# Modulation stage: each 512-column chunk split over the four 32-partition column groups of the PE array, with bias, norm gains and output rows stored in the same quartered layout

A Trainium2 kernel in raw Bass, reviewed for correctness before it was run.

## The reference

~~~python
import jax, jax.numpy as jnp
from jax import lax
import numpy as np
D_MODEL = 1024
BATCH = 1
SEQ = 1024
DEPTH = 1
DEC_BATCH = 8
DEC_SEQ = 16
PAST_LEN = 256
CHUNK = 64
MIX_WIDTH = D_MODEL
POOL_WIDTH = MIX_WIDTH // 2
POOL_GROUPS = 4
POOL_GROUP_DIM = POOL_WIDTH // POOL_GROUPS
POOL_WINDOWS = (2, 4, 8, 16)
POOL_HIST = max(POOL_WINDOWS) - 1
GMLP_WIDTH = MIX_WIDTH - POOL_WIDTH
GMLP_HEADS = 4
GMLP_HEAD_DIM = GMLP_WIDTH // GMLP_HEADS
GMLP_CHUNK = 128
PEER_HEADS = 8
PEER_NKEYS = 128
PEER_EXPERTS = PEER_NKEYS * PEER_NKEYS
PEER_TOPK = 16
PEER_DKEY = 256
PEER_DHALF = PEER_DKEY // 2
PEER_BLOCK = 256
N_MOD = 6
EPS = 1e-6
kernel_name = "hybrid_pool_gmlp_peer_stream_step"
def rmsnorm(x, g):
    xf = x.astype(jnp.float32)
    y = xf * lax.rsqrt(jnp.mean(xf * xf, axis=-1, keepdims=True) + EPS)
    return (y * g.astype(jnp.float32)).astype(x.dtype)
def modulate(h, shift, scale):
    return h * (1 + scale[:, None, :]) + shift[:, None, :]
def pool_mixer(p, hist, pos0, pool_w, pool_scale):
    B, T, _ = p.shape
    padded = jnp.concatenate([hist, p], axis=1).astype(jnp.float32)
    csum = jnp.cumsum(padded, axis=1)
    csum = jnp.concatenate([jnp.zeros_like(csum[:, :1]), csum], axis=1)
    end = csum[:, POOL_HIST + 1:]
    pos = pos0 + jnp.arange(T)
    means = []
    for g, w in enumerate(POOL_WINDOWS):
        sl = slice(g * POOL_GROUP_DIM, (g + 1) * POOL_GROUP_DIM)
        start = csum[:, POOL_HIST + 1 - w:POOL_HIST + 1 - w + T, sl]
        cnt = jnp.minimum(pos + 1, w).astype(jnp.float32)[None, :, None]
        means.append((end[..., sl] - start) / cnt)
    diff = jnp.concatenate(means, axis=-1) - p.astype(jnp.float32)
    diff = diff.reshape(B, T, POOL_GROUPS, POOL_GROUP_DIM).astype(p.dtype)
    out = jnp.einsum('btgc,gcd->btgd', diff, pool_w).reshape(B, T, POOL_WIDTH)
    return out * pool_scale
def gmlp_mixer(u, v, norm_g, ws, bs):
    B, T, _ = v.shape
    vn = rmsnorm(v.reshape(B, T, GMLP_HEADS, GMLP_HEAD_DIM), norm_g.reshape(GMLP_HEADS, GMLP_HEAD_DIM))
    n_chunk = -(-T // GMLP_CHUNK)
    pad = n_chunk * GMLP_CHUNK - T
    vp = jnp.pad(vn, ((0, 0), (0, pad), (0, 0), (0, 0))).reshape(B, n_chunk, GMLP_CHUNK, GMLP_HEADS, GMLP_HEAD_DIM)
    mask = jnp.tril(jnp.ones((GMLP_CHUNK, GMLP_CHUNK), dtype=bool))
    wm = jnp.where(mask[None], ws, jnp.zeros_like(ws))
    s = jnp.einsum('hij,bnjhc->bnihc', wm, vp) + bs.T[None, None, :, :, None]
    s = s.reshape(B, n_chunk * GMLP_CHUNK, GMLP_HEADS, GMLP_HEAD_DIM)[:, :T].reshape(B, T, GMLP_WIDTH)
    return u * s, vn.reshape(B, T, GMLP_WIDTH)
def peer_retrieve(h, wq, keys):
    N = h.shape[0]
    q = (h @ wq).reshape(N, PEER_HEADS, 2, PEER_DHALF).astype(jnp.float32)
    s = jnp.einsum('nhpc,hpkc->nhpk', q, keys.astype(jnp.float32))
    sv, si = lax.top_k(s, PEER_TOPK)
    comb = sv[:, :, 0, :, None] + sv[:, :, 1, None, :]
    cv, ci = lax.top_k(comb.reshape(N, PEER_HEADS, PEER_TOPK * PEER_TOPK), PEER_TOPK)
    i1 = jnp.take_along_axis(si[:, :, 0], ci // PEER_TOPK, axis=-1)
    i2 = jnp.take_along_axis(si[:, :, 1], ci % PEER_TOPK, axis=-1)
    expert = i1 * PEER_NKEYS + i2
    gate = jax.nn.softmax(cv, axis=-1)
    return expert, gate
def peer_apply(h, expert, gate, u_tab, v_tab):
    N, D = h.shape
    blk = min(PEER_BLOCK, N)
    nb = -(-N // blk)
    pad = nb * blk - N
    hp = jnp.pad(h, ((0, pad), (0, 0))).reshape(nb, blk, D)
    ep = jnp.pad(expert, ((0, pad), (0, 0), (0, 0))).reshape(nb, blk, PEER_HEADS, PEER_TOPK)
    gp = jnp.pad(gate.astype(h.dtype), ((0, pad), (0, 0), (0, 0))).reshape(nb, blk, PEER_HEADS, PEER_TOPK)
    def one(args):
        hb, eb, gb = args
        ub = jnp.take(u_tab, eb, axis=0)
        vb = jnp.take(v_tab, eb, axis=0)
        a = jax.nn.gelu(jnp.einsum('nd,nhkd->nhk', hb, ub), approximate=False)
        return jnp.einsum('nhk,nhkd->nd', gb * a, vb)
    out = lax.map(one, (hp, ep, gp))
    return out.reshape(nb * blk, D)[:N]
def block(x, c, pool_hist, pos0, w_ada, b_ada, g1, w_in, pool_w, pool_scale,
          gmlp_g, gmlp_ws, gmlp_bs, w_out, g2, peer_wq, peer_keys, peer_u, peer_v):
    B, T, D = x.shape
    mod = (jax.nn.silu(c) @ w_ada + b_ada).reshape(B, N_MOD, D)
    shift1, scale1, gate1, shift2, scale2, gate2 = (mod[:, i] for i in range(N_MOD))
    h = modulate(rmsnorm(x, g1), shift1, scale1)
    z = h @ w_in
    p = z[..., :POOL_WIDTH]
    u = jax.nn.gelu(z[..., POOL_WIDTH:POOL_WIDTH + GMLP_WIDTH], approximate=False)
    v = jax.nn.gelu(z[..., POOL_WIDTH + GMLP_WIDTH:], approximate=False)
    pool_out = pool_mixer(p, pool_hist, pos0, pool_w, pool_scale)
    gm_out, vn = gmlp_mixer(u, v, gmlp_g, gmlp_ws, gmlp_bs)
    mix = jnp.concatenate([pool_out, gm_out], axis=-1) @ w_out
    x = x + gate1[:, None, :] * mix
    h2 = modulate(rmsnorm(x, g2), shift2, scale2).reshape(B * T, D)
    expert, gate = peer_retrieve(h2, peer_wq, peer_keys)
    ff = peer_apply(h2, expert, gate, peer_u, peer_v).reshape(B, T, D)
    x = x + gate2[:, None, :] * ff
    new_hist = jnp.concatenate([pool_hist, p], axis=1)[:, -POOL_HIST:]
    return x, new_hist, vn
def setup_inputs(seed: int = 0) -> dict:
    key = jax.random.key(seed)
    ks = jax.random.split(key, 24)
    f32 = jnp.float32
    nrm = lambda k, shape, s: (jax.random.normal(k, shape, f32) * s).astype(f32)
    D = D_MODEL
    return {
        "x_prompt": nrm(ks[0], (BATCH, SEQ, D), 1.0),
        "x_sample": nrm(ks[1], (DEC_BATCH, DEC_SEQ, D), 1.0),
        "cache_pool": nrm(ks[2], (DEPTH, DEC_BATCH, POOL_HIST, POOL_WIDTH), 1.0),
        "c_prompt": nrm(ks[3], (BATCH, D), 1.0),
        "c_sample": nrm(ks[4], (DEC_BATCH, D), 1.0),
        "w_ada": nrm(ks[5], (DEPTH, D, N_MOD * D), 0.5 * D ** -0.5),
        "b_ada": nrm(ks[6], (DEPTH, N_MOD * D), 0.01),
        "g_norm1": 1.0 + nrm(ks[7], (DEPTH, D), 0.02),
        "w_in": nrm(ks[8], (DEPTH, D, POOL_WIDTH + 2 * GMLP_WIDTH), D ** -0.5),
        "pool_w": nrm(ks[9], (DEPTH, POOL_GROUPS, POOL_GROUP_DIM, POOL_GROUP_DIM), POOL_GROUP_DIM ** -0.5),
        "pool_scale": 1.0 + nrm(ks[10], (DEPTH, POOL_WIDTH), 0.02),
        "gmlp_norm_g": 1.0 + nrm(ks[11], (DEPTH, GMLP_WIDTH), 0.02),
        "gmlp_ws": nrm(ks[12], (DEPTH, GMLP_HEADS, GMLP_CHUNK, GMLP_CHUNK), GMLP_CHUNK ** -0.5),
        "gmlp_bs": nrm(ks[13], (DEPTH, GMLP_HEADS, GMLP_CHUNK), 0.02),
        "w_out": nrm(ks[14], (DEPTH, MIX_WIDTH, D), MIX_WIDTH ** -0.5),
        "g_norm2": 1.0 + nrm(ks[15], (DEPTH, D), 0.02),
        "peer_wq": nrm(ks[16], (DEPTH, D, PEER_HEADS * PEER_DKEY), D ** -0.5),
        "peer_keys": nrm(ks[17], (DEPTH, PEER_HEADS, 2, PEER_NKEYS, PEER_DHALF), PEER_DHALF ** -0.5),
        "peer_u": nrm(ks[18], (DEPTH, PEER_EXPERTS, D), D ** -0.5),
        "peer_v": nrm(ks[19], (DEPTH, PEER_EXPERTS, D), PEER_HEADS ** -0.5),
        "g_final": 1.0 + nrm(ks[20], (D,), 0.02),
    }
def reference(x_prompt, x_sample, cache_pool, c_prompt, c_sample, w_ada, b_ada, g_norm1, w_in,
              pool_w, pool_scale, gmlp_norm_g, gmlp_ws, gmlp_bs, w_out, g_norm2, peer_wq,
              peer_keys, peer_u, peer_v, g_final):
    xp, xs = x_prompt, x_sample
    pool_prompt_new, pool_sample_new, gmlp_v_sample_new = [], [], []
    for l in range(DEPTH):
        weights = (w_ada[l], b_ada[l], g_norm1[l], w_in[l], pool_w[l], pool_scale[l],
                   gmlp_norm_g[l], gmlp_ws[l], gmlp_bs[l], w_out[l], g_norm2[l],
                   peer_wq[l], peer_keys[l], peer_u[l], peer_v[l])
        hist0 = jnp.zeros((xp.shape[0], POOL_HIST, POOL_WIDTH), xp.dtype)
        xp, hp, _ = block(xp, c_prompt, hist0, 0, *weights)
        xs, hs, vs = block(xs, c_sample, cache_pool[l], PAST_LEN, *weights)
        pool_prompt_new.append(hp)
        pool_sample_new.append(hs)
        gmlp_v_sample_new.append(vs)
    y_prompt = rmsnorm(xp, g_final)
    y_sample = rmsnorm(xs, g_final)
    return (y_prompt, y_sample, jnp.stack(pool_prompt_new), jnp.stack(pool_sample_new), jnp.stack(gmlp_v_sample_new))
_drawn_inputs = setup_inputs
def setup_inputs(seed=0):
    import zlib
    import numpy as np
    out = dict(_drawn_inputs(seed))
    spreads = {}
    factors = {'b_ada': 4.083,
     'g_norm1': 2.884,
     'pool_scale': 8.0,
     'gmlp_norm_g': 7.663,
     'gmlp_bs': 22.408,
     'g_norm2': 24.644,
     'g_final': 8.916}
    for name, (base, spread) in spreads.items():
        noise = np.random.default_rng([zlib.crc32(name.encode()), seed]).standard_normal(out[name].shape)
        drawn = base * np.exp(spread * noise) if base else spread * noise
        out[name] = __import__('jax').numpy.asarray(drawn.astype(out[name].dtype))
    for name, factor in factors.items():
        out[name] = (out[name] * factor).astype(out[name].dtype)
    return out
~~~

## The kernel before

This version passed the check below.

Parts that the change does not touch are left out, as marked.

~~~python
import concourse.bass as bass
from concourse import mybir
from contextlib import ExitStack
F32 = mybir.dt.float32
F32R = mybir.dt.float32r
BF16 = mybir.dt.bfloat16
U32 = mybir.dt.uint32
ALU = mybir.AluOpType
ACT = mybir.ActivationFunctionType
AX = mybir.AxisListType
P = 128
D = 1024
KD = D // P
HALF = 512
PROMPT_TILES = 8
TILES = 9
PICKED = 4
MIXED = PICKED - 1
DENSE = TILES - PICKED
STREAMS, STEP = 8, 16
HIST = 15
ZW = 1536
GROUPS = 4
HEADS = 8
TOPK = 16
NKEYS = 128
BLOCK = 64
BLOCKS = DENSE * P // BLOCK
BATCH = 8
NEG = -3.0e38
EPS = 1e-6
MODS = 6
SHIFT1, SCALE1, GATE1, SHIFT2, SCALE2, GATE2 = range(MODS)
SHARED = KD * ZW
WQ_SHARED = SHARED // (KD * HALF)
class Order:
    def __init__(self, eng, sem):
        self.eng, self.sem, self.base, self.n = eng, sem, 0, 0
    def loop(self, base):
        self.base, self.n = base, 0
    def mark(self, ins):
        ins.then_inc(self.sem, 1)
        self.n += 1
    def settle(self):
        self.eng.wait_ge(self.sem, self.base + self.n)
    def then(self, ins):
        self.mark(ins)
        self.settle()
def sems(nc, stage, names):
    made = {n: nc.alloc_semaphore(name=f"{stage}_{n}") for n in names.split()}
    return type("Sems", (), made)
def input_weights(shared):
    return shared[:, :].rearrange("p (k n) -> p k n", k=KD)
def query_weights(shared, b):
    return shared[:, b * KD * HALF:(b + 1) * KD * HALF].rearrange("p (k n) -> p k n", k=KD)
def expert_memory(shared):
    ff = shared[:, 0:DENSE * D].rearrange("p (t d) -> p t d", t=DENSE)
    u0, u1, row = (shared[:, (DENSE + n) * D:(DENSE + n + 1) * D] for n in range(3))
    rows = [shared[:, (DENSE + 3 + n) * D:(DENSE + 4 + n) * D] for n in range(4)]
    return ff, [u0, u1], row, rows
def wait(eng, sem, value):
    if not isinstance(value, int) or value > 0:
        eng.wait_ge(sem, value)
def sbuf(nc, ctx, name, shape, dtype=F32):
    return ctx.enter_context(nc.sbuf_tensor(name, shape, dtype))
def psum(nc, ctx, name, shape, dtype=F32):
    return ctx.enter_context(nc.psum_tensor(name, shape, dtype))
def modulation(nc, ctx, c_prompt, c_sample, w_ada, b_ada, g1, g2, ident_in, w_in, shared, mod_rows):
    S = sems(nc, "mod", "c_in ident bias norm_g silu cT_ps cT w0 w1 w2 rows_ps rows scaled stored w_in")
    NC = 1 + STREAMS
    CHUNKS = MODS * D // HALF
    w_in_sb = input_weights(shared)
    with ExitStack() as mem:
        c_rows = sbuf(nc, mem, "c_rows", [NC, D])
        c_silu = sbuf(nc, mem, "c_silu", [NC, D])
        cT = sbuf(nc, mem, "cT", [P, KD, 16])
        ident = sbuf(nc, mem, "ident_a", [P, P])
        bias = sbuf(nc, mem, "bias", [NC, MODS * D])
        norm_g = sbuf(nc, mem, "norm_g", [NC, 2, D])
        w = [sbuf(nc, mem, f"w_ada{s}", [P, KD, HALF]) for s in range(3)]
        rows = sbuf(nc, mem, "mod_rows_sb", [NC, MODS, D])
        cT_ps = psum(nc, mem, "cT_ps", [P, KD, 16])
        rows_ps = [psum(nc, mem, f"rows_ps{s}", [NC, HALF]) for s in range(2)]
        w_loaded = [S.w0, S.w1, S.w2]
        w_view = w_ada.rearrange("(k p) n -> p k n", p=P)
        block = mem.enter_context(nc.Block())
        @block.sync
        def _(sp):
            sp.dma_start(c_rows[0:1, :], c_prompt).then_inc(S.c_in, 16)
            sp.dma_start(c_rows[1:NC, :], c_sample).then_inc(S.c_in, 16)
            sp.dma_start(ident[:, :], ident_in).then_inc(S.ident, 16)
            for c in range(CHUNKS):
                if c >= 3:
                    sp.wait_ge(S.rows_ps, c - 2)
                sp.dma_start(w[c % 3][:, :, :], w_view[:, :, c * HALF:(c + 1) * HALF]).then_inc(w_loaded[c % 3], 16)
                if c == 0:
                    sp.dma_start(bias[:, :], b_ada.partition_broadcast(NC)).then_inc(S.bias, 16)
                    sp.dma_start(norm_g[:, 0, :], g1.partition_broadcast(NC)).then_inc(S.norm_g, 16)
                    sp.dma_start(norm_g[:, 1, :], g2.partition_broadcast(NC)).then_inc(S.norm_g, 16)
                if c >= CHUNKS - KD:
                    k = c - (CHUNKS - KD)
                    sp.dma_start(w_in_sb[:, k, :], w_in[k * P:(k + 1) * P, :]).then_inc(S.w_in, 16)
            sp.wait_ge(S.w_in, 16 * KD)
        @block.scalar
        def _(act):
            act.wait_ge(S.c_in, 32)
            nc.scalar.activation(c_silu[:, :], c_rows[:, :], ACT.Silu).then_inc(S.silu, 1)
            for m in range(MODS):
                if m in (SCALE1, SCALE2):
                    act.wait_ge(S.scaled, 2 * (m // 3) + 2)
                else:
                    act.wait_ge(S.rows, 2 * m + 2)
                act.dma_start(mod_rows[:, m, :], rows[:, m, :]).then_inc(S.stored, 16)
            act.wait_ge(S.stored, 16 * MODS)
        @block.vector
        def _(dve):
            dve.wait_ge(S.cT_ps, 1)
            nc.vector.tensor_copy(cT[:, :, 0:NC], cT_ps[:, :, 0:NC]).then_inc(S.cT, 1)
            dve.wait_ge(S.bias, 16)
            dve.wait_ge(S.norm_g, 32)
            for c in range(CHUNKS):
                m, half = c // 2, slice(c % 2 * HALF, (c % 2 + 1) * HALF)
                dve.wait_ge(S.rows_ps, c + 1)
                nc.vector.tensor_tensor(rows[:, m, half], rows_ps[c % 2][:, :], bias[:, c * HALF:(c + 1) * HALF],
                                        ALU.add).then_inc(S.rows, 1)
                if m in (SCALE1, SCALE2):
                    dve.wait_ge(S.rows, c + 1)
                    nc.vector.scalar_tensor_tensor(out=rows[:, m, half], in0=rows[:, m, half], scalar=1.0,
                                                   in1=norm_g[:, m // 3, half], op0=ALU.add, op1=ALU.mult)\
                        .then_inc(S.scaled, 1)
        @block.tensor
        def _(pe):
            pe.wait_ge(S.ident, 16)
            pe.wait_ge(S.silu, 1)
            for k in range(KD):
                last = nc.tensor.transpose(cT_ps[:, k, 0:NC], c_silu[:, k * P:(k + 1) * P], ident[0:NC, 0:NC])
            last.then_inc(S.cT_ps, 1)
            pe.wait_ge(S.cT, 1)
            for c in range(CHUNKS):
                pe.wait_ge(w_loaded[c % 3], (c // 3 + 1) * 16)
                if c >= 2:
                    pe.wait_ge(S.rows, c - 1)
                for k in range(KD):
                    last = nc.tensor.matmul(rows_ps[c % 2][:, :], cT[:, k, 0:NC], w[c % 3][:, k, :],
                                            start=k == 0, stop=k == KD - 1)
                last.then_inc(S.rows_ps, 1)
class Tile:
    def __init__(self, j, offset=0):
        self.j, self.offset = j, offset
        self.n = j * 2 + offset
        self.half = j + offset // 2
        self.s = offset % 2
        known = isinstance(j, int)
        self.first = known and self.n == 0
        self.last = self.sample = known and self.n == TILES - 1
    def after(self, k):
        return Tile(self.j, self.offset + k)
def mixing(nc, ctx, x_prompt, x_sample, cache_pool, pool_w, pool_scale, gmlp_g, gmlp_ws, gmlp_bs, w_out, wq,
           ident_in, bands_in, shared, mod_rows, x1_rows, h2_rows, h2T_tiles, pool_prompt_out, pool_sample_out,
           v_sample_out):
    S = sems(nc, "mix", "passed consts early mods_in mods_sample w_out_in x0 x1 r0 r1 ws_ps ws_sb wm bs_rep zero "
                             "sumsq mean rstd h_scaled h hT_ps hT z_ps zp zu zv v_squared v_summed vmean vrstd "
                             "v_scaled vn diff diffT pool pool_mixed gmlp_ps s_biased gmlp_mixed mix mix_read "
                             "x1_ready sumsq2 mean2 rstd2 h2_scaled h2 h2T_ps h2T x1_out0 x1_out1 h2_out h2T_out outs wq")
    x_loaded, r_loaded = [S.x0, S.x1], [S.r0, S.r1]
    w_in_sb = input_weights(shared)
    x1_stored = [S.x1_out0, S.x1_out1]
    with ExitStack() as mem:
        w_out_sb = sbuf(nc, mem, "w_out_sb", [P, KD, D])
        mods = sbuf(nc, mem, "mods", [P, 2, 5, D])
        ident = sbuf(nc, mem, "ident_b", [P, P])
        bands = sbuf(nc, mem, "bands", [P, 5, GROUPS, P])
        BAND_FIRST, BAND_NEXT, BAND_SAMPLE, BAND_BEFORE, BAND_HIST = range(5)
        hist = sbuf(nc, mem, "hist", [STREAMS * HIST, HALF])
        pool_w_sb = sbuf(nc, mem, "pool_w_sb", [P, GROUPS, P])
        pool_scale_sb = sbuf(nc, mem, "pool_scale_sb", [P, GROUPS])
        gmlp_g_sb = sbuf(nc, mem, "gmlp_g_sb", [P, HALF])
        ws = sbuf(nc, mem, "ws", [P, 2, GROUPS, P])
        wmT = sbuf(nc, mem, "wmT", [P, 2, GROUPS, P])
        bs = sbuf(nc, mem, "bs", [P, 2, GROUPS, P])
        power = sbuf(nc, mem, "power", [P, GROUPS])
        x = [sbuf(nc, mem, f"x_in{s}", [P, D]) for s in range(2)]
        squares = sbuf(nc, mem, "squares", [P, D], BF16)
        squares2 = sbuf(nc, mem, "squares2", [P, D], BF16)
        sumsq = sbuf(nc, mem, "sumsq", [P, 1])
        mean = sbuf(nc, mem, "mean", [P, 1])
        rstd = sbuf(nc, mem, "rstd", [P, 1])
        sumsq2 = sbuf(nc, mem, "sumsq2", [P, 1])
        mean2 = sbuf(nc, mem, "mean2", [P, 1])
        rstd2 = sbuf(nc, mem, "rstd2", [P, 1])
        h = sbuf(nc, mem, "h", [P, D])
        hT = sbuf(nc, mem, "hT", [P, KD, P])
        p = [sbuf(nc, mem, f"p{s}", [P, HALF]) for s in range(2)]
        uT = sbuf(nc, mem, "uT", [P, GROUPS, P])
        v = sbuf(nc, mem, "v", [P, GROUPS, P])
# ... lines 196 to 204 left out
        h2T = sbuf(nc, mem, "h2T_b", [P, KD, P])
        t_ps = psum(nc, mem, "t_ps", [P, KD, P])
        z_ps = psum(nc, mem, "z_ps", [P, 3, HALF])
        mix_ps = psum(nc, mem, "mix_ps", [P, 2, HALF])
        diff_ps = psum(nc, mem, "diff_ps", [P, GROUPS, P])
        sT_ps = mix_ps[:, 0, :].rearrange("p (g t) -> p g t", g=GROUPS)
        pool_ps = mix_ps[:, 1, :].rearrange("p (g t) -> p g t", g=GROUPS)
        EARLY = 16 * (2 + STREAMS)
        CONSTS = 16 * 6
# ... lines 214 to 223 left out
        def _(sp):
# ... lines 225 to 235 left out
            sp.dma_start(mods[:, 0, 0:2, :].rearrange("p m n -> p (m n)"),
                         mod_rows[0, 0:2, :].rearrange("m n -> (m n)").partition_broadcast(P)).then_inc(S.mods_in, 16)
            sp.dma_start(ident[:, :], ident_in).then_inc(S.early, 16)
            sp.dma_start(ws[:, 0, :, :], gmlp_ws.rearrange("h i j -> i h j")).then_inc(S.early, 16)
            sp.wait_ge(S.zero, 1)
            for b in range(STREAMS):
                span = slice(b * STEP, (b + 1) * STEP)
                sp.dma_start(ws[span, 1, :, span], gmlp_ws[:, 0:STEP, 0:STEP].rearrange("h i j -> i h j"))\
                    .then_inc(S.early, 16)
            sp.dma_start(x[1][:, :], src(Tile(0, 1))).then_inc(x_loaded[1], 16)
            c = S.consts
            sp.dma_start(bs[:, 0, :, :].rearrange("p h i -> p (h i)"),
                         gmlp_bs.rearrange("h i -> (h i)").partition_broadcast(P)).then_inc(c, 16)
            sp.dma_start(gmlp_g_sb[:, :], gmlp_g.partition_broadcast(P)).then_inc(c, 16)
            sp.dma_start(pool_w_sb[:, :, :], pool_w.rearrange("g c d -> c g d")).then_inc(c, 16)
            sp.dma_start(pool_scale_sb[:, :], pool_scale.rearrange("(g c) -> c g", g=GROUPS),
# ... lines 252 to 255 left out
            sp.dma_start(mods[:, 0, 2:5, :].rearrange("p m n -> p (m n)"),
                         mod_rows[0, 2:5, :].rearrange("m n -> (m n)").partition_broadcast(P)).then_inc(S.w_out_in, 16)
            sp.dma_start(x1[0][:, :], src(Tile(0))).then_inc(r_loaded[0], 16)
            sp.dma_start(x1[1][:, :], src(Tile(0, 1))).then_inc(r_loaded[1], 16)
            for b in range(STREAMS):
                sp.dma_start(mods[b * STEP:(b + 1) * STEP, 1, :, :].rearrange("p m n -> p (m n)"),
                             mod_rows[1 + b, 0:5, :].rearrange("m n -> (m n)").partition_broadcast(STEP))\
                    .then_inc(S.mods_sample, 16)
            def period(t):
# ... lines 265 to 274 left out
            for b in range(WQ_SHARED):
                sp.dma_start(query_weights(shared, b),
                             wq[:, b * HALF:(b + 1) * HALF].rearrange("(k p) n -> p k n", p=P)).then_inc(S.wq, 16)
            sp.wait_ge(S.vn, TILES)
            sp.dma_start(v_sample_out.rearrange("l b t c -> (l b t) c"), v[:, :, :].rearrange("p g c -> p (g c)"))\
# ... lines 280 to 283 left out
        def _(pool):
            pool.memset(ws[:, 1, :, :], 0.0).then_inc(S.zero, 1)
            pool.memset(power[:, :], -0.5).then_inc(S.zero, 1)
            pool.wait_ge(S.zero, 2)
            def root(t):
                pool.wait_ge(S.mean, t.n + 1)
# ... lines 290 to 337 left out
        def _(act):
# ... lines 339 to 348 left out
            def copy_hT(t):
                act.wait_ge(S.hT_ps, t.n + 1)
                wait(act, S.z_ps, t.n * 3)
                for half in (slice(0, 4), slice(4, 8)):
                    nc.scalar.activation(hT[:, half, :], t_ps[:, half, :], ACT.Copy).then_inc(S.hT, 1)
            def copy_h2T(t):
                act.wait_ge(S.h2T_ps, t.n + 1)
                wait(act, S.h2T_out, t.n * 16)
                for half in (slice(0, 4), slice(4, 8)):
                    nc.scalar.activation(h2T[:, half, :], t_ps[:, half, :], ACT.Copy).then_inc(S.h2T, 1)
            def take_p(t):
# ... lines 360 to 396 left out
        def _(dve):
            def norm_x(t):
                kind = int(t.sample)
                dve.wait_ge(S.sumsq, t.n + 1)
                nc.vector.tensor_scalar(mean[:, :], sumsq[:, :], 1.0 / D, EPS, ALU.mult, ALU.add).then_inc(S.mean, 1)
                dve.wait_ge(S.rstd, t.n + 1)
                wait(dve, S.hT_ps, t.n)
                nc.vector.scalar_tensor_tensor(out=h[:, :], in0=x[t.s][:, :], scalar=rstd[:, :],
                                               in1=mods[:, kind, SCALE1, :], op0=ALU.mult, op1=ALU.mult)\
                    .then_inc(S.h_scaled, 1)
                dve.wait_ge(S.h_scaled, t.n + 1)
                nc.vector.tensor_tensor(h[:, :], h[:, :], mods[:, kind, SHIFT1, :], ALU.add).then_inc(S.h, 1)
            def mean_x1(t):
                dve.wait_ge(S.sumsq2, t.n + 1)
                nc.vector.tensor_scalar(mean2[:, :], sumsq2[:, :], 1.0 / D, EPS, ALU.mult, ALU.add)\
                    .then_inc(S.mean2, 1)
            def norm_x1(t):
# ... lines 414 to 417 left out
                nc.vector.scalar_tensor_tensor(out=h2[:, :], in0=x1[t.s][:, :], scalar=rstd2[:, :],
                                               in1=mods[:, kind, SCALE2, :], op0=ALU.mult, op1=ALU.mult)\
                    .then_inc(S.h2_scaled, 1)
                dve.wait_ge(S.h2_scaled, t.n + 1)
                nc.vector.tensor_tensor(h2[:, :], h2[:, :], mods[:, kind, SHIFT2, :], ALU.add).then_inc(S.h2, 1)
            def norm_v(t):
                dve.wait_ge(S.zv, t.n + 1)
                nc.vector.tensor_tensor(vsq[:, :, :], v[:, :, :], v[:, :, :], ALU.mult).then_inc(S.v_squared, 1)
                dve.wait_ge(S.v_squared, t.n + 1)
                nc.vector.tensor_reduce(vsum[:, :], vsq[:, :, :], AX.X, ALU.add).then_inc(S.v_summed, 1)
                dve.wait_ge(S.v_summed, t.n + 1)
                nc.vector.tensor_scalar(vsum[:, :], vsum[:, :], 1.0 / P, EPS, ALU.mult, ALU.add).then_inc(S.vmean, 1)
                dve.wait_ge(S.vrstd, t.n + 1)
                nc.vector.tensor_tensor(v[:, :, :], v[:, :, :], vrstd[:, :].rearrange("p (g c) -> p g c", c=1)
                                        .to_broadcast([P, GROUPS, P]), ALU.mult).then_inc(S.v_scaled, 1)
                dve.wait_ge(S.v_scaled, t.n + 1)
                nc.vector.tensor_tensor(v[:, :, :], v[:, :, :],
                                        gmlp_g_sb[:, :].rearrange("p (g c) -> p g c", g=GROUPS), ALU.mult)\
                    .then_inc(S.vn, 1)
            def mix_gmlp(t):
                dve.wait_ge(S.gmlp_ps, t.n + 1)
                nc.vector.tensor_tensor(sT[:, :, :], sT_ps, bs[:, int(t.sample), :, :], ALU.add)\
                    .then_inc(S.s_biased, 1)
                dve.wait_ge(S.s_biased, t.n + 1)
                dve.wait_ge(S.zu, t.n + 1)
                nc.vector.tensor_tensor(mixT[:, 4:8, :], uT[:, :, :], sT[:, :, :], ALU.mult).then_inc(S.gmlp_mixed, 1)
            def mix_pool(t):
                dve.wait_ge(S.pool, t.n + 1)
                nc.vector.tensor_tensor(mixT[:, 0:4, :], pool_ps, pool_scale_sb[:, :]
                                        .rearrange("p (g c) -> p g c", c=1).to_broadcast([P, GROUPS, P]), ALU.mult)\
                    .then_inc(S.pool_mixed, 1)
            def add_mix(t):
                dve.wait_ge(S.mix, t.n + 1)
                nc.vector.tensor_tensor(gated[:, :], mix_ps[:, :, :].rearrange("p a n -> p (a n)"),
                                        mods[:, int(t.sample), GATE1, :], ALU.mult).then_inc(S.mix_read, 1)
                dve.wait_ge(S.mix_read, t.n + 1)
                dve.wait_ge(r_loaded[t.s], (t.half + 1) * 16)
                nc.vector.tensor_tensor(x1[t.s][:, :], x1[t.s][:, :], gated[:, :], ALU.add).then_inc(S.x1_ready, 1)
            def period(t):
                if not t.first:
# ... lines 458 to 487 left out
            norm_x1(Tile(0, TILES - 1))
        @block.tensor
        def _(pe):
            def transpose_h(t):
# ... lines 492 to 494 left out
                for k in range(KD):
                    last = nc.tensor.transpose(t_ps[:, k, :], h[:, k * P:(k + 1) * P], ident[:, :])
                last.then_inc(S.hT_ps, 1)
            def project(t, b):
# ... lines 499 to 501 left out
                for k in range(KD):
                    if b != 1:
                        last = nc.tensor.matmul(z_ps[:, b, :], hT[:, k, :], w_in_sb[:, k, b * HALF:(b + 1) * HALF],
                                                start=k == 0, stop=k == KD - 1)
                if b == 1:
                    for g in range(GROUPS):
                        chan = slice(HALF + g * P, HALF + (g + 1) * P)
                        for k in range(KD):
                            last = nc.tensor.matmul(z_ps[:, 1, g * P:(g + 1) * P], w_in_sb[:, k, chan], hT[:, k, :],
                                                    start=k == 0, stop=k == KD - 1)
                last.then_inc(S.z_ps, 1)
            def difference(t):
# ... lines 514 to 520 left out
                for g in range(GROUPS):
                    chan = slice(g * P, (g + 1) * P)
                    last = nc.tensor.matmul(diff_ps[:, g, :], p[t.s][:, chan], bands[:, now, g, :],
                                            start=True, stop=t.first)
                    if not t.first:
                        last = nc.tensor.matmul(diff_ps[:, g, :], rows[:, chan], before[:, g, :],
                                                start=False, stop=True)
                last.then_inc(S.diff, 1)
            def mix_tokens(t):
                pe.wait_ge(S.vn, t.n + 1)
                wait(pe, S.mix_read, t.n)
                for g in range(GROUPS):
                    last = nc.tensor.matmul(sT_ps[:, g, :], v[:, g, :], wmT[:, int(t.sample), g, :],
                                            start=True, stop=True)
                last.then_inc(S.gmlp_ps, 1)
            def mix_channels(t):
                pe.wait_ge(S.diffT, t.n + 1)
                for g in range(GROUPS):
                    last = nc.tensor.matmul(pool_ps[:, g, :], pool_w_sb[:, g, :], diffT[:, g, :],
                                            start=True, stop=True)
                last.then_inc(S.pool, 1)
            def transpose_h2(t):
# ... lines 543 to 549 left out
                for k in range(KD):
                    last = nc.tensor.transpose(t_ps[:, k, :], h2[:, k * P:(k + 1) * P], ident[:, :])
                last.then_inc(S.h2T_ps, 1)
            def project_out(t):
                pe.wait_ge(S.gmlp_mixed, t.n + 1)
                pe.wait_ge(S.pool_mixed, t.n + 1)
                for b in range(2):
                    for k in range(KD):
                        last = nc.tensor.matmul(mix_ps[:, b, :], mixT[:, k, :], w_out_sb[:, k, b * HALF:(b + 1) * HALF],
                                                start=k == 0, stop=k == KD - 1)
                last.then_inc(S.mix, 1)
# ... lines 561 to 576 left out
            for kind in range(2):
                for g in range(GROUPS):
                    last = nc.tensor.transpose(z_ps[:, kind, g * P:(g + 1) * P], ws[:, kind, g, :], ident[:, :])
            last.then_inc(S.ws_ps, 1)
            transpose_h(Tile(0))
# ... lines 582 to 589 left out
def routing(nc, ctx, wq, keys, u_table, v_table, ident_in, shared, h2_rows, h2T_tiles, gate_blocks, picks):
    S = sems(nc, "route", "passed consts wq experts_in iota h2 keys_ps keysT q_ps q qT_ps qT scores "
# ... lines 592 to 594 left out
    HP = HEADS * 2
    WIDE, NARROW = 4, 12
    NW = WIDE * TOPK
    SUMS = NW + NARROW * 4
    with ExitStack() as mem:
        wq_sb = [query_weights(shared, b) for b in range(WQ_SHARED)] + \
                [sbuf(nc, mem, "wq_sb", [P, KD, HALF])[:, :, :]]
        keysT = sbuf(nc, mem, "keysT", [P, HP, NKEYS])
        ident = sbuf(nc, mem, "ident_c", [P, P])
        h2T = sbuf(nc, mem, "h2T", [P, KD, P])
        q = sbuf(nc, mem, "q", [P, 4, P])
# ... lines 606 to 629 left out
        iota_keys = sbuf(nc, mem, "iota_keys", [P, NKEYS, BATCH], BF16)
        s_ps = psum(nc, mem, "s_ps", [P, HP, NKEYS])
        q_ps = psum(nc, mem, "q_ps", [P, HALF])
        x_ps = psum(nc, mem, "x_ps", [P, 4, P])
        place_ps = psum(nc, mem, "place_ps", [P, 2, 4, NKEYS])
        stored = [S.out0, S.out1]
        ids, idsT, gatesT, acts = picks
        fetched = dense[0][:, :, :].rearrange("p (n i) j -> p n (i j)", n=8)
        token_row = dense[1][:, 0:D // BLOCK, :].rearrange("p i j -> p (i j)")
        row_loaded = [S.u0, S.u1, S.u2, S.u3, S.u4, S.u5, S.u6, S.u7]
        SLOTS = HEADS * TOPK
        BATCHES = P // BATCH
# ... lines 642 to 660 left out
        def _(sp):
            sp.dma_start(work.rearrange("k (n c) -> k n c", n=HP), keys.rearrange("h s k c -> k (h s) c"))\
                .then_inc(S.consts, 16)
            sp.dma_start(ident[:, :], ident_in).then_inc(S.consts, 16)
            sp.dma_start(h2T[:, :, :].rearrange("p k t -> p (k t)"), h2T_tiles[0, :, :]).then_inc(S.h2, 16)
            sp.dma_start(token_row, h2_rows[0, :, :]).then_inc(S.row_in, 16)
            sp.dma_start(wq_sb[3], wq[:, 3 * HALF:4 * HALF].rearrange("(k p) n -> p k n", p=P)).then_inc(S.wq, 16)
            def load_h2(t):
                sp.wait_ge(S.q_ps, t * 4)
                sp.dma_start(h2T[:, :, :].rearrange("p k t -> p (k t)"),
                             h2T_tiles[bass.ds(t, 1), :, :].rearrange("a p d -> p (a d)")).then_inc(S.h2, 16)
            def store(d):
                for half in range(2):
                    sp.wait_ge(S.placed, d * 32 + 2 + 16 * (half + 1))
                    sp.dma_start(gate_blocks[bass.ds(d * 2 + half, 1), :, :, :].rearrange("a p i j -> p (a i j)"),
                                 dense[half][:, :, :].rearrange("p i j -> p (i j)")).then_inc(stored[half], 16)
            for t in range(1, TILES - 1):
                load_h2(t)
# ... lines 679 to 690 left out
            for half in range(2):
                sp.wait_ge(stored[half], DENSE * 16)
        @block.gpsimd
        def _(pool):
# ... lines 695 to 705 left out
            def place(t):
                d = t - PICKED
                pool.wait_ge(S.slotsT, t * 2 + 2)
                for b in range(BATCHES):
                    wait_for_placed(pool, d, b)
                    pool.wait_ge(S.right_hot, d * BATCHES + b + 1)
                    nc.gpsimd.tensor_tensor(
                        right[b % 2][:, :, :], right_hot[b % 2][:, :, :].rearrange("p i t -> p t i"),
                        gateT[:, b * BATCH:(b + 1) * BATCH].rearrange("p (t o) -> p t o", o=1)
                        .to_broadcast([P, BATCH, NKEYS]), ALU.mult).then_inc(S.right, 1)
            def period(choose, done, prepare):
                indexed, placed = split(done)
# ... lines 718 to 724 left out
        def _(act):
# ... lines 726 to 754 left out
            def take_gates(d, b):
                half = b * 2 // BATCHES
                if b * 2 % BATCHES == 0:
                    wait(act, stored[half], d * 16)
                for g in range(2):
                    act.wait_ge(S.place_ps, (d * BATCHES + b) * 2 + g + 1)
# ... lines 761 to 793 left out
        def _(dve):
            own = Order(dve, S.dve)
            PER_TILE = 141
# ... lines 797 to 800 left out
            work3 = work.rearrange("p (n k) -> p n k", n=HP)
            low, high = slice(0, 8), slice(8, 16)
            def two_lists(t, rows):
                for n in range(HP):
# ... lines 805 to 857 left out
            def chosen_ranks(t, rows):
# ... lines 859 to 900 left out
                nc.vector.tensor_tensor(slots[:, 0:2, :, :].rearrange("p s h k -> p (s h) k"), hit[:, :, 0, :],
                                        hit[:, :, 1, :], ALU.add).then_inc(S.keyed, 1)
            def expert_ids(t):
                dve.wait_ge(S.keyed, t + 1)
                nc.vector.scalar_tensor_tensor(out=slots[:, 0, :, :], in0=slots[:, 0, :, :], scalar=float(NKEYS),
                                               in1=slots[:, 1, :, :], op0=ALU.mult, op1=ALU.add).then_inc(S.expert, 1)
                dve.wait_ge(S.expert, t + 1)
                nc.vector.tensor_copy(ids[:, t, :], slots[:, 0, :, :].rearrange("p h k -> p (h k)"))\
# ... lines 909 to 914 left out
            def softmax(t):
# ... lines 916 to 918 left out
                nc.vector.tensor_tensor(slots[:, 2, :, :], soft[:, :, :],
                                        total[:, :].rearrange("p (h o) -> p h o", o=1)
                                        .to_broadcast([P, HEADS, TOPK]), ALU.mult).then_inc(S.gate_ready, 1)
                assert own.n == PER_TILE, own.n
            def hot_rows(d, b):
# ... lines 924 to 1046 left out
def experts(nc, ctx, u_table, v_table, g_final, ident_in, shared, mod_rows, x1_rows, h2_rows, sums_rows, gate_blocks,
            picks, y_prompt, y_sample):
    S = sems(nc, "exp", "passed consts zero h_hi h_lo u0 u1 gates0 gates1 v00 v01 v10 v11 uT_ps uT_hi uT_lo act_ps gelu "
# ... lines 1050 to 1053 left out
    EXPERTS = NKEYS * NKEYS
    EB = EXPERTS // P
    PAIRS = EB // 2
    TOKENS = DENSE * P
    GROUPS_A = 2
    GROUP = TOKENS // GROUPS_A
    OUTPUTS = 2 * DENSE
    RING = 2
    SEGMENT = PAIRS // PICKED
    PER_PAIR = P // SEGMENT
    DOTS = (PICKED - 1) * P
    ROWS = DOTS + P
    MIXED_PAIRS = MIXED * SEGMENT
    with ExitStack() as mem:
# ... lines 1068 to 1093 left out
        FINAL = range(TILES)
# ... lines 1095 to 1122 left out
        def _(sp):
            for loaded in (S.u0, S.u1, S.row_in):
                sp.sem_inc(loaded, 16)
            sp.dma_start(ident[:, :], ident_in).then_inc(S.consts, 16)
            def load_u(e, s):
                wait(sp, S.uT_ps, e)
# ... lines 1129 to 1136 left out
            def store(t):
                if t < PROMPT_TILES:
                    dst = y_prompt[0, t * P:(t + 1) * P, :]
                else:
                    dst = y_sample.rearrange("b t d -> (b t) d")
                sp.dma_start(dst, total(t)).then_inc(S.stored, 16)
            def pair(c, parity, half, s, opens=None):
                last = isinstance(c, int) and c == PAIRS - 1
# ... lines 1145 to 1169 left out
            sp.wait_ge(S.mixed1, MIXED_PAIRS)
            sp.dma_start(g_last, g_final.partition_broadcast(P)).then_inc(S.g_last, 16)
            sp.dma_start(gate2[0], mod_rows[0, GATE2, :].partition_broadcast(P)).then_inc(S.gate2_0, 16)
            for b in range(STREAMS):
                sp.dma_start(gate2[1][b * STEP:(b + 1) * STEP, :], mod_rows[1 + b, GATE2, :].partition_broadcast(STEP))\
# ... lines 1175 to 1191 left out
            for n in (TILES - 2, TILES - 1):
                sp.wait_ge(S.final, n + 1)
                store(FINAL[n])
            sp.wait_ge(S.stored, TILES * 16)
        @block.gpsimd
        def _(pool):
            pool.memset(power[:, :], -0.5).then_inc(S.zero, 1)
            pool.iota(column[:, :], pattern=[[1, 32]], base=0, channel_multiplier=0,
                      allow_small_or_imprecise_dtypes=True).then_inc(S.column, 1)
# ... lines 1201 to 1231 left out
            pool.wait_ge(S.h_lo, DENSE)
            pool.memset(ff[:, :, :], 0.0).then_inc(S.zero, 1)
            for c in range(PAIRS):
                fetch_half(c, 1, c * PER_PAIR + 4)
                fetch_half(c + 1, 0, c * PER_PAIR + 8)
            pool.wait_ge(S.gate2_0, 16)
            pool.wait_ge(S.gate2_1, 16 * STREAMS)
            pool.wait_ge(S.zero, 2)
            for n in range(TILES + 1):
                if n < TILES:
# ... lines 1242 to 1316 left out
        def _(dve):
# ... lines 1318 to 1340 left out
            def collect(c, n):
# ... lines 1342 to 1344 left out
                part = ff[:, n // 2, (n % 2) * HALF:(n % 2 + 1) * HALF]
                nc.vector.tensor_tensor(part, part, y_ps[n % RING][:, :], ALU.add).then_inc(S.y_free, 1)
            def use(c, k):
                n = c * PER_PAIR + k
# ... lines 1349 to 1359 left out
            def add_row(n, slot):
# ... lines 1361 to 1363 left out
                if slot == 0:
                    nc.vector.tensor_scalar(added, rows[n % 4], mT[:, 0:1], None, ALU.mult).then_inc(S.used, 1)
                else:
                    dve.wait_ge(S.used, n)
                    nc.vector.scalar_tensor_tensor(out=added, in0=rows[n % 4], scalar=mT[:, slot:slot + 1], in1=added,
                                                   op0=ALU.mult, op1=ALU.add).then_inc(S.used, 1)
            def weigh_slots(t):
                dve.wait_ge(S.slot_act, t + 1)
                nc.vector.tensor_tensor(mT[:, :], mT[:, :], gatesT[:, t, :], ALU.mult).then_inc(S.mT, 1)
                dve.wait_ge(S.mT, t + 1)
            def spread_half(c, half):
# ... lines 1375 to 1379 left out
                nc.vector.scalar_tensor_tensor(
                    out=spread[:, half, :, :],
                    in0=column[:, :].rearrange("p (o k) -> p o k", o=1).to_broadcast([P, 4, 32]), scalar=float(at),
                    in1=mT[:, :].rearrange("p (q c) -> p q c", q=4)[:, :, at:at + 1].to_broadcast([P, 4, 32]),
                    op0=ALU.is_equal, op1=ALU.mult).then_inc(spread_done[half], 1)
            def pair(c):
                opens, closes = c % SEGMENT == 0, (c + 1) % SEGMENT == 0
# ... lines 1387 to 1435 left out
            for c in range(PAIRS):
                if c == 1:
                    dve.wait_ge(S.zero, 2)
                pair(c)
            def add_x1(n):
                t = FINAL[n]
                dve.wait_ge(S.weighted, n + 1)
                dve.wait_ge((S.x1_0, S.x1_1, S.x1_2, S.x1_3)[n % 4], n // 4 * 16 + 16)
                nc.vector.tensor_tensor(total(t), total(t), x1[n % 4], ALU.add).then_inc(S.summed, 1)
            def mean_of(n):
                dve.wait_ge(S.sumsq, n + 1)
                nc.vector.tensor_scalar(mean[:, n:n + 1], sumsq[:, n:n + 1], 1.0 / D, EPS, ALU.mult, ALU.add)\
                    .then_inc(S.mean, 1)
            def normed(n):
# ... lines 1450 to 1453 left out
                nc.vector.scalar_tensor_tensor(out=total(t), in0=total(t), scalar=rstd[:, n:n + 1], in1=g_last,
                                               op0=ALU.mult, op1=ALU.mult).then_inc(S.final, 1)
            def finish(n):
                if 1 <= n <= TILES:
# ... lines 1458 to 1470 left out
        def _(pe):
# ... lines 1472 to 1508 left out
            def turn_acts(t):
                if t:
                    pe.wait_ge(S.used, t * P)
                    pe.wait_ge(S.sums, t * 2)
                nc.tensor.transpose(picked_ps[0][:, 0:P], acts[:, :], ident[:, :]).then_inc(S.turned, 1)
            def mix_picked(c, half, opens, closes):
                pe.wait_ge(spread_done[half], c + 1)
# ... lines 1516 to 1547 left out
def program(nc, a, outs):
    y_prompt, y_sample, pool_prompt_out, pool_sample_out, v_sample_out = outs
    with ExitStack() as ctx:
        mod_rows = nc.dram_tensor("mod_rows", (1 + STREAMS, MODS, D), F32, kind="Internal").ap()
        x1_rows = nc.dram_tensor("x1_rows", (TILES, P, D), F32, kind="Internal").ap()
        h2T_tiles = nc.dram_tensor("h2T_tiles", (TILES, P, D), F32, kind="Internal").ap()
        h2_rows = nc.dram_tensor("h2_rows", (TILES, P, D), F32, kind="Internal").ap()
        sums_rows = nc.dram_tensor("sums_rows", (PICKED, P, D), F32, kind="Internal").ap()
        gate_blocks = nc.dram_tensor("gate_blocks", (BLOCKS, P, NKEYS, BLOCK), F32, kind="Internal").ap()
        shared = ctx.enter_context(nc.sbuf_tensor("shared", [P, SHARED], F32))
# ... lines 1558 to 1570 left out
_INS = ['x_prompt', 'x_sample', 'cache_pool', 'c_prompt', 'c_sample', 'w_ada', 'b_ada', 'g_norm1', 'w_in', 'pool_w',
        'pool_scale', 'gmlp_norm_g', 'gmlp_ws', 'gmlp_bs', 'w_out', 'g_norm2', 'peer_wq', 'peer_keys', 'peer_u',
        'peer_v', 'g_final']
_OUTS = [(1, 1024, 1024), (8, 16, 1024), (1, 1, 15, 512), (1, 8, 15, 512), (1, 8, 16, 512)]
# ... lines 1575 to 1593 left out
def kernel(**inputs):
# ... lines 1595 to 1601 left out
    for name, a in given.items():
        arrays[f"in_{name}"] = a
        args[name] = nc.dram_tensor(f"in_{name}", a.shape, F32, kind="ExternalInput").ap()
    outs = [nc.dram_tensor(f"out_{i}", shape, F32, kind="ExternalOutput").ap() for i, shape in enumerate(_OUTS)]
# ... lines 1606 to 1609 left out
~~~

## The change

The stage computes silu(c) @ w_ada + b_ada for nine conditioning rows, which used only nine of the 128 output partitions. The change pads the stationary operand to 32 columns with zeros and sends each 128-column quarter of a chunk to its own 32-partition quadrant of PSUM. A chunk then becomes four small matmuls per contraction step in separate column tiles, and each VectorE pass handles [128, 128] instead of [9, 512]. Bias and gain are loaded in the quartered layout, and the stores put the quarters back in order in `mod_rows`.

~~~diff
--- before.py
+++ after.py
@@ -65,23 +65,24 @@
     return ctx.enter_context(nc.sbuf_tensor(name, shape, dtype))
 def psum(nc, ctx, name, shape, dtype=F32):
     return ctx.enter_context(nc.psum_tensor(name, shape, dtype))
 def modulation(nc, ctx, c_prompt, c_sample, w_ada, b_ada, g1, g2, ident_in, w_in, shared, mod_rows):
-    S = sems(nc, "mod", "c_in ident bias norm_g silu cT_ps cT w0 w1 w2 rows_ps rows scaled stored w_in")
+    S = sems(nc, "mod", "c_in ident zero bias norm_g silu cT_ps cT w0 w1 w2 rows_ps rows scaled stored w_in")
     NC = 1 + STREAMS
     CHUNKS = MODS * D // HALF
+    QUARTERS, ROOM = 4, 32
     w_in_sb = input_weights(shared)
     with ExitStack() as mem:
         c_rows = sbuf(nc, mem, "c_rows", [NC, D])
         c_silu = sbuf(nc, mem, "c_silu", [NC, D])
-        cT = sbuf(nc, mem, "cT", [P, KD, 16])
+        cT = sbuf(nc, mem, "cT", [P, KD, ROOM])
         ident = sbuf(nc, mem, "ident_a", [P, P])
-        bias = sbuf(nc, mem, "bias", [NC, MODS * D])
-        norm_g = sbuf(nc, mem, "norm_g", [NC, 2, D])
+        bias = sbuf(nc, mem, "bias", [P, CHUNKS, P])
+        norm_g = sbuf(nc, mem, "norm_g", [P, 2, 2, P])
         w = [sbuf(nc, mem, f"w_ada{s}", [P, KD, HALF]) for s in range(3)]
-        rows = sbuf(nc, mem, "mod_rows_sb", [NC, MODS, D])
+        rows = sbuf(nc, mem, "mod_rows_sb", [P, CHUNKS, P])
         cT_ps = psum(nc, mem, "cT_ps", [P, KD, 16])
-        rows_ps = [psum(nc, mem, f"rows_ps{s}", [NC, HALF]) for s in range(2)]
+        rows_ps = [psum(nc, mem, f"rows_ps{s}", [P, P]) for s in range(2)]
         w_loaded = [S.w0, S.w1, S.w2]
         w_view = w_ada.rearrange("(k p) n -> p k n", p=P)
         block = mem.enter_context(nc.Block())
         @block.sync
@@ -93,11 +94,16 @@
                 if c >= 3:
                     sp.wait_ge(S.rows_ps, c - 2)
                 sp.dma_start(w[c % 3][:, :, :], w_view[:, :, c * HALF:(c + 1) * HALF]).then_inc(w_loaded[c % 3], 16)
                 if c == 0:
-                    sp.dma_start(bias[:, :], b_ada.partition_broadcast(NC)).then_inc(S.bias, 16)
-                    sp.dma_start(norm_g[:, 0, :], g1.partition_broadcast(NC)).then_inc(S.norm_g, 16)
-                    sp.dma_start(norm_g[:, 1, :], g2.partition_broadcast(NC)).then_inc(S.norm_g, 16)
+                    for q in range(QUARTERS):
+                        room = slice(q * ROOM, (q + 1) * ROOM)
+                        sp.dma_start(bias[room, :, :], b_ada.rearrange("(c q n) -> q c n", c=CHUNKS, q=QUARTERS)[q]
+                                     .partition_broadcast(ROOM)).then_inc(S.bias, 16)
+                        for i, g in enumerate((g1, g2)):
+                            sp.dma_start(norm_g[room, i, :, :],
+                                         g.rearrange("(c q n) -> q c n", c=2, q=QUARTERS)[q]
+                                         .partition_broadcast(ROOM)).then_inc(S.norm_g, 16)
                 if c >= CHUNKS - KD:
                     k = c - (CHUNKS - KD)
                     sp.dma_start(w_in_sb[:, k, :], w_in[k * P:(k + 1) * P, :]).then_inc(S.w_in, 16)
             sp.wait_ge(S.w_in, 16 * KD)
@@ -109,25 +115,28 @@
                 if m in (SCALE1, SCALE2):
                     act.wait_ge(S.scaled, 2 * (m // 3) + 2)
                 else:
                     act.wait_ge(S.rows, 2 * m + 2)
-                act.dma_start(mod_rows[:, m, :], rows[:, m, :]).then_inc(S.stored, 16)
-            act.wait_ge(S.stored, 16 * MODS)
+                for q in range(QUARTERS):
+                    act.dma_start(mod_rows[:, m, :].rearrange("r (c q n) -> q r c n", c=2, q=QUARTERS)[q],
+                                  rows[q * ROOM:q * ROOM + NC, m * 2:m * 2 + 2, :]).then_inc(S.stored, 16)
+            act.wait_ge(S.stored, 16 * MODS * QUARTERS)
         @block.vector
         def _(dve):
+            nc.vector.memset(cT[:, :, :], 0.0).then_inc(S.zero, 1)
+            dve.wait_ge(S.zero, 1)
             dve.wait_ge(S.cT_ps, 1)
             nc.vector.tensor_copy(cT[:, :, 0:NC], cT_ps[:, :, 0:NC]).then_inc(S.cT, 1)
-            dve.wait_ge(S.bias, 16)
-            dve.wait_ge(S.norm_g, 32)
+            dve.wait_ge(S.bias, 16 * QUARTERS)
+            dve.wait_ge(S.norm_g, 32 * QUARTERS)
             for c in range(CHUNKS):
-                m, half = c // 2, slice(c % 2 * HALF, (c % 2 + 1) * HALF)
+                m = c // 2
                 dve.wait_ge(S.rows_ps, c + 1)
-                nc.vector.tensor_tensor(rows[:, m, half], rows_ps[c % 2][:, :], bias[:, c * HALF:(c + 1) * HALF],
-                                        ALU.add).then_inc(S.rows, 1)
+                nc.vector.tensor_tensor(rows[:, c, :], rows_ps[c % 2][:, :], bias[:, c, :], ALU.add).then_inc(S.rows, 1)
                 if m in (SCALE1, SCALE2):
                     dve.wait_ge(S.rows, c + 1)
-                    nc.vector.scalar_tensor_tensor(out=rows[:, m, half], in0=rows[:, m, half], scalar=1.0,
-                                                   in1=norm_g[:, m // 3, half], op0=ALU.add, op1=ALU.mult)\
+                    nc.vector.scalar_tensor_tensor(out=rows[:, c, :], in0=rows[:, c, :], scalar=1.0,
+                                                   in1=norm_g[:, m // 3, c % 2, :], op0=ALU.add, op1=ALU.mult)\
                         .then_inc(S.scaled, 1)
         @block.tensor
         def _(pe):
             pe.wait_ge(S.ident, 16)
@@ -140,10 +149,11 @@
                 pe.wait_ge(w_loaded[c % 3], (c // 3 + 1) * 16)
                 if c >= 2:
                     pe.wait_ge(S.rows, c - 1)
                 for k in range(KD):
-                    last = nc.tensor.matmul(rows_ps[c % 2][:, :], cT[:, k, 0:NC], w[c % 3][:, k, :],
-                                            start=k == 0, stop=k == KD - 1)
+                    for q in range(QUARTERS):
+                        last = nc.tensor.matmul(rows_ps[c % 2][q * ROOM:(q + 1) * ROOM, :], cT[:, k, :],
+                                                w[c % 3][:, k, q * P:(q + 1) * P], start=k == 0, stop=k == KD - 1)
                 last.then_inc(S.rows_ps, 1)
 class Tile:
     def __init__(self, j, offset=0):
         self.j, self.offset = j, offset
~~~

## The check

The check is the build for the chip, then a run in the instruction-level simulator with its race detector on. The run must end, and the outputs must be finite and agree with the reference within bounds. The ways it can end:

A. it passes
B. a data race: two accesses to the same memory (SBUF, PSUM or DRAM) that nothing orders, a PSUM bank conflict among them
C. a semaphore race: a wait that different increments can meet, or an increment or clear that is not ordered with a wait and can change what the wait sees
D. deadlock or hang: instructions wait on each other for ever, whether the build finds the cycle, the simulator stops, or the run times out
E. NaN or inf turns up in an output or on the way
F. wrong values: finite, but they differ from the reference by more than the check allows
G. a read of memory that was never written or still holds another tile's data, or an access out of bounds
H. the build refuses the kernel: no space, an operand or instruction that the hardware rules do not allow, or a check of the builder such as low-precision accumulation
I. the chip stops the program with an error

## The review, before the run

**Interleaved accumulation groups.** With `k` outside and `q` inside, four groups are open in one bank at once. Each issues its own `start=k == 0`. If a start cleared the whole bank across all partitions, quarters 0 to 2 would lose their k=0 term. The Trainium skill's PSUM page gives the zero region as bank × written 32-partition quadrant, and calls groups in different quadrants independent. Each output is exactly `q * ROOM:(q + 1) * ROOM`, one quadrant. The expert stage's 32-wide `spread` operand, four to a half, suggests that the passing kernel already does this.

**Column tiles.** Outputs start at 0, 32, 64 and 96 with M=32 and K=128. All four are legal column positions, derived from the output's start partition.

**PSUM placement.** `rows_ps` shrinks from 2 KiB to 512 B per partition. PE writes chunk c while VectorE may still read chunk c-1, since `pe.wait_ge(S.rows, c - 1)` only clears c-2. The two buffers must therefore be in different banks. The old order already put a 512 B `cT_ps` before full-bank `rows_ps` tensors. A matmul output cannot cross a bank, so the allocator does not pack blindly. Rounding every tensor to a bank fits that. An allocator that only avoids straddling would put all three tensors in one bank and collide. This is the place that deserves the least trust.

**Uninitialised reads.** `cT` columns 9 to 31 now feed the array. The memset covers the whole tile, `S.zero` orders it before the copy into `0:NC`, and `S.cT` orders the copy before PE. All 128 rows of `rows_ps` are written, so the full-height add reads nothing unwritten. Four `room` slices cover all partitions of `bias` and `norm_g`.

**Layouts.** Bias source index is c·512 + q·128 + n, matching weight column `c * HALF + q * P + n`. The gain index is the same with c in 0..1, and `norm_g[:, m // 3, c % 2, :]` selects g1 for m=1 and g2 for m=4. The store view is [9, 2, 128] on both sides, with source chunks `m * 2:m * 2 + 2`. Only the nine real rows of each quadrant are stored.

**Counts.**
- Bias: 4 DMAs, 64 against `16 * QUARTERS`.
- Gains: 8 DMAs, 128 against `32 * QUARTERS`.
- Stores: 24 DMAs, 384 against `16 * MODS * QUARTERS`.
- `S.rows` still rises once per chunk, so `2 * m + 2` holds. `S.scaled` reaches 2 and then 4, as waited for.
- `S.rows_ps` rises on the q=3, k=7 matmul. Matmuls complete in order, so all quarters are covered.

**Reuse in flight.** A weight slot is reloaded after `S.rows_ps` reaches c-2, meaning the chunk that last used it is finished. `rows` is never reused; later chunks write other columns than the stores read. The in-place scale waits for its own add.

**Deadlock.** SP issues all bias and gain loads at c=0, before its first wait at c=3. VectorE can therefore always drain chunk 0.

**Space.** Bias and rows fall from 24 KiB to 6 KiB each and gains from 8 to 2, while `cT` grows to 1 KiB. One semaphore is added, apparently within the 256 on the core, of which some are reserved.

**Build.** `partition_broadcast` was visibly used only on one-dimensional views; here it receives [12, 128] and [2, 128]. Prepending a zero step gives three dimensions with a unit last step, which a DMA can take. A one-dimensional restriction would refuse it. `[q]` on a rearranged view is ordinary indexing.

**Numerics.** The contraction order over k and the fp32 dtype are unchanged, so the routing downstream should see the same values.

Chances: A 81%, B 6%, C 1%, D 1%, E 1%, F 3%, G 1%, H 5%, I 1%.

Forecast: A.

## The result

The version passed the check. It also gave the right result on a Trainium2 chip.

## Which parts matter

Each of these was run through the same check:

- the change without its part at lines 97 to 99 (from `sp.dma_start(bias[:, :], b_ada.partition_broadcast(NC)).then_inc(S.bia`) of the kernel before: was refused by the build ("AssertionError: in_.size() = 55296, out.size() = 196608 in_.shape = (9, 6144), out.shape = (128, 12, 128) /   line 1611, in kernel: program(nc, args, outs) /   line 1564, in program: modulation(nc, ctx, a["c_prompt"], a["c_sample"], a["w_ada"][0], a["b_ada"][0], a["g_norm1"][0],")
- the change without its part at lines 113 to 129 (from `act.dma_start(mod_rows[:, m, :], rows[:, m, :]).then_inc(S.stored, 16)`) of the kernel before: was refused by the build ("AssertionError: in_.size() = 16384, out.size() = 9216 in_.shape = (128, 128), out.shape = (9, 1024) /   line 1613, in kernel: program(nc, args, outs) /   line 1566, in program: modulation(nc, ctx, a["c_prompt"], a["c_sample"], a["w_ada"][0], a["b_ada"][0], a["g_norm1"][0],")
- the change without its part at lines 144 to 145 (from `last = nc.tensor.matmul(rows_ps[c % 2][:, :], cT[:, k, 0:NC], w[c % 3]`) of the kernel before: was refused by the build ("AssertionError: matmul output partition dimension mismatch: expected 9 (lhsT free dimension), but got 128 /   line 1615, in kernel: program(nc, args, outs) /   line 1568, in program: modulation(nc, ctx, a["c_prompt"], a["c_sample"], a["w_ada"][0], a["b_ada"][0], a["g_norm1"][0],")

## Why

The riskiest place is the matmul loop with `for k` outside and `for q` inside. Four accumulation groups are open in one bank, and each issues `start=k == 0`. They stay apart because each output is `rows_ps[c % 2][q * ROOM:(q + 1) * ROOM, :]` with `ROOM` equal to 32. Each group therefore owns one 32-partition quadrant. The Trainium skill's PSUM page gives the region that a first matmul clears as the bank times the quadrants it writes, and calls groups in different quadrants independent.

A near relative would break. Suppose the four quarters lay side by side in columns of the same 32 partitions, with `k` still outside. The start of quarter 1 would clear the bits of quarter 0, whose k=1 matmul would then overwrite its partial sum. Quarters 0 to 2 would lose their k=0 term. This was not run.

The second place is the index map. Weight columns come from `w[c % 3][:, k, q * P:(q + 1) * P]`, so quadrant q of chunk c holds columns c·512 + q·128 + n. The bias view `"(c q n) -> q c n"` and the gain view use the same order. The store takes chunks `m * 2:m * 2 + 2` through `"r (c q n) -> q r c n"`, which puts each quarter back. A bias view of `"(q c n) -> q c n"` would have the same shape and element count but would add the wrong columns. This was not run.

The three runs with a part left out were all refused by the build on a shape: 55296 elements against 196608 for the bias load, 16384 against 9216 for the store, and 9 partitions against 128 for the matmul. They show that these parts must change together. They do not test order, because the kernel never ran. The middle run took out the store, the memset, the raised waits and the new adds together and stopped at the store, so it says nothing of the memset.

The memset leaves zeros in `cT` columns 9 to 31, which become output rows 9 to 31 of each quadrant. The store reads only `q * ROOM:q * ROOM + NC`, so those rows never reach `mod_rows`. Whether the check would object without the memset was not run. Its order is sound: `dve.wait_ge(S.zero, 1)` stands before the copy, and `pe.wait_ge(S.cT, 1)` before the matmuls.

The counts close. Bias gets 4 × 16 = 64 against `16 * QUARTERS`, gains 8 × 16 = 128 against `32 * QUARTERS`, and stores 24 × 16 = 384 against `16 * MODS * QUARTERS`. `S.rows` rises once per chunk to 12, and the store for m=5 waits for 12. `S.rows_ps` rises on the last of the 32 matmuls of a chunk, and matmuls complete in order.

The evidence does not show where the 512-byte `rows_ps` tensors lie. For c of 2 or more, `pe.wait_ge(S.rows, c - 1)` lets PE write one buffer while VectorE may still read the other, so a shared bank could collide. The pass shows that no conflict was reported. That each tensor gets its own bank is the likely reason, but no printed line states it.

## On a chip

This version also gave the right result on a Trainium2 chip, so the clearing by quadrant and the four column tiles are not left open for the case that ran. The PSUM state inherited from an earlier kernel is covered for `rows_ps` in the code by `start=k == 0` in every quadrant.

## The review in hindsight

The forecast of A was right. The deciding step was to match each output slice to exactly one quadrant and to read the clearing rule as bank times quadrant, which disposed of the four interleaved starts. The index map and the semaphore counts were worked out with real numbers and hold.

The doubt over `partition_broadcast` on a two-dimensional view was fair, and the build accepted it.

One support was weaker than it looked. The remark that the expert stage's `spread` operand "suggests that the passing kernel already does this" proves nothing from the printed lines, though the argument did not need it. The account under uninitialised reads was right; it did not go on to join the padded columns to the later remark that only nine rows per quadrant are stored. Joined, they show that stray values in the padding could not reach `mod_rows`. The bank placement was rightly named as least certain, and the runs leave its cause unproved.

## What to carry to other kernels

When several accumulation groups, each with its own start, are interleaved in one PSUM bank, check that each owns whole 32-partition quadrants; the Trainium skill's PSUM page makes such groups independent by quadrant, not by column. When a layout is permuted, follow one index through weights, bias, gains and store. The build here refused mismatched sizes, but sizes do not reveal a permutation of equal size, so check the order by hand.
